# A change to a kernel

A Trainium2 kernel in raw Bass. Each change is traced through the code before it is run; then its result is given, and at the end why.

## The inputs

From the reference program:

~~~python
D_MODEL = 1024
BATCH = 1
SEQ = 256
DEPTH = 1
GRID_W = 64
CTX_LEN = 256
N_MOD = 6
EPS = 1e-6
MLA_HEADS = 4
MLA_Q_RANK = 256
MLA_KV_RANK = 128
MLA_NOPE = 128
MLA_ROPE = 64
MLA_V = 128
MLA_QK = MLA_NOPE + MLA_ROPE
ROPE_AXIS = MLA_ROPE // 2
ROPE_BASE = 10000.0
Q_BLOCK = 128
ML_HEADS = 4
ML_QK = 64
ML_V = 128
ML_CHUNK = 64
CONV_W = 3
FGATE_BIAS_LO = 3.0
FGATE_BIAS_HI = 6.0
MLA_COLS = MLA_Q_RANK + MLA_KV_RANK + MLA_ROPE
ML_COLS = 2 * ML_HEADS * ML_QK + 2 * ML_HEADS * ML_V + 4 * ML_HEADS
IN_COLS = MLA_COLS + ML_COLS
MIX_WIDTH = MLA_HEADS * MLA_V + ML_HEADS * ML_V
PEER_HEADS = 8
N_KEYS = 128
N_EXPERTS = N_KEYS * N_KEYS
PEER_DK = 256
PEER_DKH = PEER_DK // 2
PEER_TOPK = 16
PEER_BLOCK = 128
DEPTH_2 = 2
HEAD_DIM = 64
N_ATTN_HEADS = 8
ATTN_WIDTH = N_ATTN_HEADS * HEAD_DIM
DILATED_PATTERNS = ((128, 1), (512, 4), (2048, 16))
ROPE_THETA = 10000.0
NEG_INF = -1e30
N_DELTA_HEADS = 4
DELTA_DK = 128
DELTA_DV = 128
DELTA_K_WIDTH = N_DELTA_HEADS * DELTA_DK
def setup_inputs(seed=0):
    out = dict(first_inputs(seed))
    for name, value in second_inputs(seed + 1).items():
        if name != "x":
            out[name + "_2"] = value
    return out
def setup_inputs(seed=0):
    import zlib
    import numpy as np
    out = dict(_drawn_inputs(seed))
    spreads = {}
    factors = {'g_norm1': 8.0,
     'g_cq': 8.0,
     'g_ckv': 8.0,
     'g_qn': 8.0,
     'g_kn': 8.0,
     'b_igate': 64.0,
     'g_mlstm': 51.064,
     'g_norm2': 22.992,
     'ffn_conv_b_2': 26.751,
     'dn_norm_w_2': 8.0,
     'norm_pre_mix_2': 4.618,
     'norm_post_mix_2': 7.254,
     'norm_pre_ffn_2': 5.313,
     'norm_post_ffn_2': 7.549}
    for name, (base, spread) in spreads.items():
        noise = np.random.default_rng([zlib.crc32(name.encode()), seed]).standard_normal(out[name].shape)
        drawn = base * np.exp(spread * noise) if base else spread * noise
        out[name] = __import__('jax').numpy.asarray(drawn.astype(out[name].dtype))
    for name, factor in factors.items():
        out[name] = (out[name] * factor).astype(out[name].dtype)
    return out
~~~

## The kernel

This version passes the check below. Parts that the changes do not touch are left out, as marked.

~~~python
from contextlib import ExitStack
import numpy as np
import concourse.bass as bass
from concourse import mybir
F32 = mybir.dt.float32
U32 = mybir.dt.uint32
ALU = mybir.AluOpType
ACT = mybir.ActivationFunctionType
AX = mybir.AxisListType
P = 128
D = 1024
KT = D // P
SEQ, CTX = 256, 256
ALL = SEQ + CTX
EPS = 1e-6
# ... lines 16 to 24 left out
DH = 4
# ... lines 26 to 33 left out
IDENT = 0
# ... lines 35 to 43 left out
BASE = NCONST
# ... lines 45 to 90 left out
def program(nc, a, out):
    with ExitStack() as ctx:
        sems = {}
        def sem(name):
            if name not in sems:
                sems[name] = ctx.enter_context(nc.semaphore(name))
            return sems[name]
        X = ctx.enter_context(nc.sbuf_tensor("residual", [P, 2, D], F32))
        XT = ctx.enter_context(nc.sbuf_tensor("activations_T", [P, KT * ALL], F32))
        RING = ctx.enter_context(nc.sbuf_tensor("weight_ring", [P, WSLOTS, SLOT], F32))
# ... lines 101 to 104 left out
        PS = ctx.enter_context(nc.psum_tensor("psum", [P, 8, 512], F32))
# ... lines 106 to 119 left out
        ident = v(IDENT, P)
# ... lines 121 to 205 left out
        XTP = v(0, KT, SEQ, of=XT)
# ... lines 207 to 212 left out
        Z2 = v(BASE + 5120, 2, 512)
# ... lines 214 to 217 left out
        TQ = v(BASE + 9216, 3, 2, 512)
# ... lines 219 to 221 left out
        TI = v(C0, 8, P)
        TU = v(C0 + 1024, 8, P)
# ... lines 224 to 242 left out
        TB = [v(at_, 3, 4, 2 * P) for at_ in (BASE + 2048, C0 + 8192)]
# ... lines 244 to 246 left out
        ASUM2 = [v(BASE + 3072, 4, P), v(BASE + 3584, 4, P), v(2048, 4, P, of=XT), v(2560, 4, P, of=XT)]
        CVT = [v(at_, 3, 4, 2 * P) for at_ in (BASE + 9216, C0, BASE + 9216)]
        CVB = [v(at_, 2, 2, SEQ) for at_ in (C0 + 6656, C0 + 5120, C0 + 6656)]
        VP1, VP5, VP35, VU2, VU3 = (v(C0 + 11264 + 256 * n, 2, P) for n in range(5))
# ... lines 251 to 263 left out
        SS, MS, RS, HALF, MX, SM, RC, MN = (small(32) for _ in range(8))
# ... lines 265 to 277 left out
        AE, GT, BT, GC, ST1, ST2 = small(4), *(small(2, 4) for _ in range(5))
# ... lines 279 to 334 left out
        for L in range(DEPTH):
# ... lines 336 to 347 left out
        for L in range(DEPTH):
# ... lines 349 to 362 left out
        d_full, d_free, a_full, a_free = sem("d_full"), sem("d_free"), sem("a_full"), sem("a_free")
        block = ctx.enter_context(nc.Block())
        @block.tensor
        def _(pe):
            mm, turn = nc.tensor.matmul, nc.tensor.transpose
            c = {"d": 0, "a": 0, "w": 0}
            def bank_d():
                c["d"] += 1
                if c["d"] > 4:
                    pe.wait_ge(d_free, c["d"] - 4)
                return PS[:, (c["d"] - 1) % 4, :]
            def bank_a():
                c["a"] += 1
                if c["a"] > 4:
                    pe.wait_ge(a_free, c["a"] - 4)
                return PS[:, 4 + (c["a"] - 1) % 4, :]
# ... lines 379 to 383 left out
            def was_read(ring, back=0):
                last_read[ON_PE[c["w"] - 1 - back]] = (ring, c[ring])
# ... lines 386 to 780 left out
            for L in range(DEPTH):
# ... lines 782 to 789 left out
                def row_products(bank, half, tiles, k0, t0, columns, j0, f0):
                    e = slice(half * 256, half * 256 + 256)
                    for k in range(4):
                        ins = mm(bank[:, e], tiles[:, k0 + k, t0:t0 + P], columns[:, j0 + k, f0:f0 + 256], start=k == 0, stop=k == 3)
                    return ins
# ... lines 795 to 822 left out
                def attend():
# ... lines 824 to 832 left out
                    if 1 <= h <= PAIRS:
                        pe.wait_ge(sem("at_p"), PAIRS * L + h)
                        for e in range(2):
                            o = bank_a()
                            for s in range(3):
                                ins = turn(o[:, s * P:(s + 1) * P], ETMP[:, (h - 1) % 2, e, s, :], ident)
                            ins.then_inc(a_full, 1)
                        turned.append(c["a"])
                    if h >= 2:
                        h -= 2
                        pe.wait_ge(a_free, turned[h])
                        o = bank_a()
# ... lines 845 to 852 left out
                t1, t2, t4 = (V2T[:, n, :, :] for n in range(3))
                o = bank_d()
                row_products(o, 0, XTP, 0, 0, w, 0, 0)
                row_products(o, 1, XTP, 4, 0, w, 4, 0).then_inc(d_full, 1)
                m["values"] = c["d"]
# ... lines 858 to 864 stand in the diff
                    for g in range(2):
                        o = bank_a()
                        for q in range(4):
                            f, i = 2 * g + q // 2, q % 2
                            ins = turn(o[:, q * P:(q + 1) * P], QKR[:, wh, i, f * P:(f + 1) * P], ident)
# ... lines 870 to 872 left out
                row_products(o, 0, ASUM2[1], 0, 0, t2, 0, 0)
                row_products(o, 1, ASUM2[2], 0, 0, w, 0, 256).then_inc(d_full, 1)
                o = bank_d()
                row_products(o, 0, XTP, 4, P, t4, 0, 0).then_inc(d_full, 1)
                was_read("d")
                pe.wait_ge(a_free, m["qkt"])
                attend()
                zw = weights(520)
                o = bank_a()
                for k in range(KT):
                    g = 32 * (k % 4)
                    ins = mm(o[g:g + 32, 0:SEQ], zw[:, k, 488:520], XTP[:, k, :], start=k < 4, stop=k >= 4)
                ins.then_inc(a_full, 1)
                m["ba_groups"] = c["a"]
                def rates():
                    pe.wait_ge(sem("four_ready"), 1)
                    pe.wait_ge(a_free, m["ba_groups"])
                    o = bank_a()
# ... lines 891 to 900 left out
                def decays_spread():
                    pe.wait_ge(d_free, m["gc"])
                    for g in range(2):
                        o = bank_d()
                        for q in range(4):
                            h, i = 2 * g + q // 2, q % 2
                            ins = turn(o[:, q * P:(q + 1) * P], GC[:, i, h:h + 1].to_broadcast([P, P]), ident)
                        ins.then_inc(d_full, 1)
                m["tq"] = []
                def columns_turned(wh):
                    pe.wait_ge(sem("cv_silu"), 6 * L + 2 * wh + 2)
                    for i in range(2):
                        o = bank_a()
                        for h in range(DH):
                            ins = turn(o[:, h * P:(h + 1) * P], CV[:, wh * 4 + h, i * P:(i + 1) * P], ident)
                        ins.then_inc(a_full, 1)
                        m["tq"].append(c["a"])
                m["conv"] = []
                for b in range(3):
                    w = weights(512)
                    t1, t2, t4 = (CVT[b][:, n, :, :] for n in range(3))
                    o = bank_d()
                    products(o, 0, 0, 0, w, XTP[:, 0:4, 0:P])
                    products(o, 1, 4, 0, w, XTP[:, 4:8, 0:P]).then_inc(d_full, 1)
                    m["conv"].append(c["d"])
# ... lines 926 to 932 stand in the diff
                    attend()
                    if b == 2:
# ... lines 935 to 962 stand in the diff
                    b, i = next(piece)
                    o = bank_d()
                    for k in range(4):
                        ins = mm(o, MIX2[:, k, i * P:(i + 1) * P], wout[b][:, k, :], start=k == 0, stop=k == 3)
                    ins.then_inc(d_full, 1)
                pe.wait_ge(sem("bt_ready"), L + 1)
                for i in range(2):
                    o = bank_a()
                    for h in range(DH):
                        ins = turn(o[:, h * P:(h + 1) * P], ST2[:, i, h:h + 1].to_broadcast([P, P]), ident)
# ... lines 973 to 977 left out
                def by_keys(F, pieces=((0, 0), (1, 1), (1, 0))):
                    for i, j in pieces:
                        o = bank_d()
                        for h in range(DH):
# ... lines 982 to 985 left out
                pe.wait_ge(sem("t_init"), L + 1)
# ... lines 987 to 996 left out
                def below(lv, half):
                    if lv == 1:
                        pe.wait_ge(sem("am_second"), 2 * L + half + 1)
                    elif lv < 6:
                        pe.wait_ge(sem("am_ready"), 4 * L + lv - 1)
# ... lines 1002 to 1042 left out
                pe.wait_ge(sem("vb_ready"), L + 1)
# ... lines 1044 to 1105 left out
                for b in range(FBLK):
# ... lines 1107 to 1124 left out
                    if b:
                        made = 4 * fast_block(L, b)
                        t1, t2, t4 = (TB[b % 2][:, n, :, :] for n in range(3))
                        o = bank_d()
                        products(o, 0, 0, 0, w, XTP[:, 0:4, 0:P])
                        products(o, 1, 4, 0, w, XTP[:, 4:8, 0:P]).then_inc(d_full, 1)
# ... lines 1131 to 1135 left out
                        products(o, 1, 0, 0, t1, ASUM[0]).then_inc(d_full, 1)
# ... lines 1137 to 1142 left out
                        products(o, 0, 0, 0, t4, XTP[:, 4:8, P:2 * P]).then_inc(d_full, 1)
# ... lines 1144 to 1196 left out
        def _(sp):
# ... lines 1198 to 1203 left out
            def first_load(b):
                for k in range(4):
                    dst, src = first_piece(b, k)
                    sp.dma_start(dst, src).then_inc(sem(f"first_in{b}_{k}"), 16)
# ... lines 1208 to 1211 left out
            sp.dma_start(BROW[:, :], ba[:, 0:2 * D].to_broadcast([2, 2 * D])).then_inc(sem("brow_in"), 16)
# ... lines 1213 to 1215 left out
            sp.dma_start(ident, a["consts"][:, IDENT:IDENT + P]).then_inc(sem("ident_in"), 16)
# ... lines 1217 to 1223 left out
            sp.dma_start(GB[:, :], a["gate_bias"].to_broadcast([P, 16])).then_inc(sem("small_in"), 16)
# ... lines 1225 to 1228 left out
            sp.dma_start(AB2[:, :, :], a["decay"].to_broadcast([P, 16]).rearrange("p (l n) -> p l n", l=DEPTH)).then_inc(sem("small_in"), 16)
# ... lines 1230 to 1232 left out
            for dst, piece in ((MODB[:, 0, :], 2), (MODB[:, 1, :], 3), (MODB[:, 2, :], 4), (MODB[:, 3, :], 5)):
                sp.dma_start(dst, ba[:, piece * D:(piece + 1) * D].to_broadcast([P, D])).then_inc(sem("modb_in"), 16)
# ... lines 1235 to 1248 left out
        def _(pool):
            nc.gpsimd.memset(HALF[:, :], -0.5).then_inc(sem("half"), 1)
            pool.wait_ge(sem("half"), 1)
            norm = iter(range(1, 100))
            def rsqrt(n, lo=0):
                pool.wait_ge(sem("ms_ready"), next(norm))
                nc.gpsimd.tensor_tensor(RS[:, lo:n], MS[:, lo:n], HALF[:, lo:n], ALU.pow).then_inc(sem("rs_ready"), 1)
# ... lines 1256 to 1258 left out
            for lo, hi, name in ((0, QR, "g_cq"), (QR, QR + KVR, "g_ckv"), (384, 576, "g_qn"), (576, 768, "g_kn")):
                pool.dma_start(GAIN[:, lo:hi], a[name].to_broadcast([P, hi - lo])).then_inc(sem("gain_in"), 16)
            pool.dma_start(GOUT[:, :], a["g_mlstm"].to_broadcast([P, 512])).then_inc(sem("gout_in"), 16)
# ... lines 1262 to 1305 left out
            for L in range(DEPTH):
# ... lines 1307 to 1319 left out
                for lv in range(2, 6):
                    if lv == 2:
                        pool.wait_ge(d_free, m["level"][0])
                    if lv > 2:
                        pool.wait_ge(d_full, m["level"][lv - 2])
                    nc.gpsimd.tensor_tensor(AM[:, lv % 2, :, :], AT[:, 0:2, :, :].rearrange("p s h j -> p (s h) j"),
                                            level[:, lv, :].unsqueeze(1).to_broadcast([P, 8, P]), ALU.mult).then_inc(sem("am_ready"), 1)
# ... lines 1327 to 1352 left out
        def _(act):
            af = nc.scalar.activation
            c = {"a": 0}
            def full():
                c["a"] += 1
                act.wait_ge(a_full, c["a"])
                return PS[:, 4 + (c["a"] - 1) % 4, :]
            def squares(jobs):
# ... lines 1361 to 1364 left out
                ins.then_inc(sem("ss_ready"), 1)
# ... lines 1366 to 1370 left out
            ins.then_inc(sem("ss_ready"), 1)
# ... lines 1372 to 1391 left out
            ins.then_inc(sem("ss_ready"), 1)
# ... lines 1393 to 1404 left out
            for f in range(4):
                n = at["ml_qk"][f]
                act.wait_ge(d_full, n)
                act.mul(qkf[f], PS[:, (n - 1) % 4, 0:SEQ if f < 2 else ALL], CONVW[:, f, 1:2]).then_inc(sem("centre_tap"), 1)
# ... lines 1409 to 1454 left out
            def head_squares(i, hp, o):
# ... lines 1456 to 1461 left out
                if hp:
                    act.drain().then_inc(sem("ss_ready"), 1)
# ... lines 1464 to 1501 left out
            for n, (i, hp) in enumerate(BATCHES[:3]):
                exponentials(n)
                mla()
                if n == 2:
# ... lines 1506 to 1510 left out
                    ins.then_inc(sem("ss_ready"), 1)
# ... lines 1512 to 1527 left out
            def output_taken():
                for b in range(2):
                    n = at["out1"] - 1 + b
                    act.wait_ge(d_full, n)
                    act.copy(MIX1[b], PS[:, (n - 1) % 4, :]).then_inc(d_free, 1)
            coming = {4: output_taken, 5: lambda: scores(0, 1), 24: lambda: queries(0, 2), 31: lambda: scores(0, 2),
                      38: lambda: h2_turned(1), 46: lambda: queries(0, 3), 54: lambda: scores(0, 3), 12: lambda: pick_exp(1), 29: lambda: pick_exp(2)}
            def turned(i):
                for h in range(2):
                    o = full()
                    act.copy(XTP[:, 4 * h:4 * h + 4, i * P:(i + 1) * P], o.rearrange("p (k t) -> p k t", k=4)).then_inc(a_free, 1)
            for n in range(2 * PICKS):
# ... lines 1540 to 1577 left out
                act.mul(DIAG[:, j % ND, :], ident, PICKW[:, i, m:m + 1]).then_inc(sem("diag"), 1)
            for L in range(DEPTH):
# ... lines 1580 to 1586 left out
                part = "p (g t) -> p g t"
                act.wait_ge(d_full, m["values"])
                act.copy(VP1, PS[:, (m["values"] - 1) % 4, 0:256].rearrange(part, g=2)).then_inc(sem("cv_copy"), 1)
                act.wait_ge(d_full, m["values"] + 1)
                act.copy(VP5, PS[:, m["values"] % 4, 256:512].rearrange(part, g=2)).then_inc(sem("cv_copy"), 1)
# ... lines 1592 to 1622 left out
                def column_squares(wh):
                    for i in range(2):
                        o = full()
                        for h in range(DH):
                            n = wh * 8 + i * 4 + h
                            act.drain()
# ... lines 1629 to 1635 stand in the diff
                            ins = act.mul(CV[:, n, :], CVB[b][:, f, g, :], CW2[:, L, n, 3:4])
                        ins.then_inc(sem("cv_tap"), 1)
                for b in range(3):
# ... lines 1639 to 1645 stand in the diff
                    if b == 0:
                        o = full()
                        ob = o[:, 0:16].rearrange("p (i n) -> p i n", i=2)
                        act.copy(BT[:, :, :], ob[:, :, 0:4])
                        act.copy(ST1[:, :, :], ob[:, :, 4:8]).then_inc(a_free, 1)
# ... lines 1651 to 1655 left out
                    if b == 1:
                        act.wait_ge(sem("sp_in"), L + 1)
                        af(ST2[:, :, :], ST1[:, :, :], ACT.Abs)
                        af(AE[:, :], AB2[:, L, 0:4], ACT.Exp)
                        af(BT[:, :, :], BT[:, :, :], ACT.Exp, scale=-1.0)
                        act.drain()
                        af(ST2[:, :, :], ST2[:, :, :], ACT.Exp, scale=-1.0).then_inc(sem("sp_exp"), 1)
                        attend()
                        act.wait_ge(sem("sp_plus1"), L + 1)
                        af(ST2[:, :, :], ST2[:, :, :], ACT.Ln).then_inc(sem("sp_ln"), 1)
                        silus(0, 2)
                    if b == 2:
                        column_squares(0)
                silus(2, 4)
                def columns_turned(wh):
# ... lines 1671 to 1692 stand in the diff
                    act.copy(T[:, 4 * half:4 * half + 4, :], o[:, 0:4 * width].rearrange("p (h j) -> p h j", h=4)).then_inc(a_free, 1)
                for half in range(2):
                    heads_of(TW, half, 64)
                for lv in range(1, 6):
                    for half in range(2):
                        heads_of(TU, half, P)
                        if lv < 5:
# ... lines 1700 to 1703 left out
                for i in range(2):
                    o = full()
                    squares([(v(C0 + 3072 + (4 * i + h) * P, P), o[:, h * P:(h + 1) * P], i * 4 + h) for h in range(DH)])
# ... lines 1707 to 1714 left out
                def halves(i, half):
                    for h in range(2):
                        e = slice(h * 512, h * 512 + 512)
                        ins = af(YSQ[:, e], half(h), ACT.Square, accum_out=SS[:, 16 + 2 * i + h:17 + 2 * i + h])
                    ins.then_inc(sem("ss_ready"), 1)
# ... lines 1720 to 1737 left out
                for b in range(FBLK):
                    if b:
                        first = m["fast"][b]
                        act.wait_ge(d_full, first)
                        act.copy(CP1, PS[:, (first - 1) % 4, 0:2 * P].rearrange("p (g t) -> p g t", g=2)).then_inc(sem("fast_copy"), 1)
                        act.wait_ge(d_full, first + 1)
                        act.copy(CP5, PS[:, first % 4, 2 * P:4 * P].rearrange("p (g t) -> p g t", g=2)).then_inc(sem("fast_copy"), 1)
# ... lines 1745 to 1766 left out
                act.copy(CQ1, PS[:, 4 + m["acc"] % 4, :]).then_inc(sem("out_copied"), 1)
                out_squares(0, 0, 1)
                act.wait_ge(sem("acc_full"), 4 * L + 4)
                act.copy(CQ5, PS[:, 4 + (m["acc"] + 3) % 4, :]).then_inc(sem("out_copied"), 1)
                out_squares(0, 1, 2).then_inc(sem("ss_ready"), 1)
# ... lines 1772 to 1778 left out
                out_squares(1, 0, 4).then_inc(sem("ss_ready"), 1)
# ... lines 1780 to 1783 left out
        def _(dve):
            tt, ts, stt, ttr = nc.vector.tensor_tensor, nc.vector.tensor_scalar, nc.vector.scalar_tensor_tensor, nc.vector.tensor_tensor_reduce
            copy = nc.vector.tensor_copy
            c = {"d": 0, "norm": 0}
            def full():
                c["d"] += 1
                dve.wait_ge(d_full, c["d"])
                return PS[:, (c["d"] - 1) % 4, :]
            def mean_of(parts):
                c["norm"] += 1
                dve.wait_ge(sem("ss_ready"), c["norm"])
                for lo, hi, width in parts:
                    ins = ts(MS[:, lo:hi], SS[:, lo:hi], 1.0 / width, EPS, ALU.mult, ALU.add)
                ins.then_inc(sem("ms_ready"), 1)
            def rsqrt_of_mean(parts):
                mean_of(parts)
                dve.wait_ge(sem("rs_ready"), c["norm"])
            def bcast(ap, at_, shape):
                return ap.unsqueeze(at_).to_broadcast(shape)
# ... lines 1803 to 1830 left out
            def tokens_normed(lo, hi):
                rsqrt_of_mean([(lo, hi, D)])
                for n in range(lo, hi):
                    ts(HN[:, n, :], X[:, n, :] if n < 2 else XC[:, n - 2, :], RS[:, n:n + 1], None, ALU.mult).then_inc(sem("hn_ready"), 1)
            def tokens_scaled(which, e, ready):
                for k in range(5):
                    ts(XTv[:, k, e], XTv[:, k, e], MSC[:, k, which:which + 1], MSH[:, k, which:which + 1], ALU.mult, ALU.add).then_inc(sem(ready), 1)
# ... lines 1838 to 1859 left out
            tt(FOUR, FOUR, ident[:, 120:128], ALU.add).then_inc(sem("four_ready"), 1)
# ... lines 1861 to 1884 left out
            tt(LT2[:, :, :], GATE[:, :, 8:16], bcast(GB[:, 8:16], 1, [P, 4, 8]), ALU.add).then_inc(sem("fx_ready"), 1)
# ... lines 1886 to 1901 left out
            dve.wait_ge(sem("rs_ready"), c["norm"])
# ... lines 1903 to 1937 left out
            def mla_probabilities():
                u = next(mla_early, None)
                if u is not None:
# ... lines 1941 to 1943 left out
                    ts(EXPS[:, (u - 1) % 2, :], EXPS[:, (u - 1) % 2, :], RC[:, u - 1:u], None, ALU.mult).then_inc(sem("mla_p"), 1)
            def mla():
                u = next(mla_step)
                if u < 8:
# ... lines 1948 to 1951 left out
                    ts(MX[:, u:u + 1], MN[:, u:u + 1], -float(QK) ** -0.5, None, ALU.mult).then_inc(sem("mla_max"), 1)
# ... lines 1953 to 1958 left out
            ts(LT1[:, :, :], LT1[:, :, :], 1.0, None, ALU.add).then_inc(sem("lf_plus1"), 1)
# ... lines 1960 to 1972 left out
            def gate(i):
                dve.wait_ge(sem("rs_ready"), c["norm"])
# ... lines 1975 to 1981 left out
            def h2_end(i):
                dve.wait_ge(sem("rs_ready"), c["norm"])
                dve.drain()
                for h in range(2):
                    e = slice(h * 512, h * 512 + 512)
                    stt(H2[i][:, e], H2[i][:, e], RS[:, i:i + 1], MODB[:, 1, e], ALU.mult, ALU.add).then_inc(sem("h2_ready"), 1)
# ... lines 1988 to 2006 left out
            def search(k):
# ... lines 2008 to 2042 left out
                tt(gw, BEST[:, 0:n, :], BEST[:, 0:n, 0:1].to_broadcast([P, n, TOPK]), ALU.subtract).then_inc(sem("best_ready"), 1)
            def pick_softmax(k):
# ... lines 2045 to 2052 left out
                tt(gw, gw, bcast(SUM2[:, 0:n], 2, [P, n, TOPK]), ALU.mult).then_inc(sem("g_pick"), 1)
            def pre_norm(i, loads):
# ... lines 2055 to 2058 left out
                ts(HN2[:, i, :], HN2[:, i, :], RS[:, i:i + 1], None, ALU.mult).then_inc(sem("hn2_ready"), 1)
            def post_norm(i, weighted_by_gain):
                c["norm"] += 1
                dve.wait_ge(sem("ss_ready"), c["norm"])
                ts(MS[:, i:i + 1], SS[:, 16 + 2 * i:17 + 2 * i], 1.0 / D, EPS, ALU.mult, ALU.add)
                dve.drain()
                stt(MS[:, i:i + 1], SS[:, 17 + 2 * i:18 + 2 * i], 1.0 / D, MS[:, i:i + 1], ALU.mult, ALU.add).then_inc(sem("ms_ready"), 1)
                weighted_by_gain()
                dve.wait_ge(sem("rs_ready"), c["norm"])
                dve.drain()
                stt(X[:, i, :], MON[:, i, :], RS[:, i:i + 1], X[:, i, :], ALU.mult, ALU.add).then_inc(sem("x_ready"), 1)
# ... lines 2070 to 2080 left out
            def add_row(n):
# ... lines 2082 to 2086 left out
                if n in opened:
                    ts(ACC, row, w, None, ALU.mult).then_inc(sem("v_added"), 1)
# ... lines 2089 to 2098 left out
            for n, (i, hp) in enumerate(BATCHES):
# ... lines 2100 to 2113 left out
                ts(FLO[:, :], FLO[:, :], 88.0, None, ALU.min).then_inc(sem("ml_max"), 1)
# ... lines 2115 to 2144 left out
                if n == 2:
# ... lines 2146 to 2157 left out
                    dve.wait_ge(sem("ss_ready"), c["norm"])
                    ts(MS[:, 0:1], SS[:, 16:17], 1.0 / D, EPS, ALU.mult, ALU.add)
                    dve.drain()
                    stt(MS[:, 0:1], SS[:, 17:18], 1.0 / D, MS[:, 0:1], ALU.mult, ALU.add).then_inc(sem("ms_ready"), 1)
# ... lines 2162 to 2177 left out
            for n in range(2 * PICKS):
# ... lines 2179 to 2213 left out
                if n == AHEAD - 4:
                    dve.wait_ge(sem("rs_ready"), c["norm"])
                    ts(HN2[:, 0, :], HN2[:, 0, :], RS[:, 0:1], None, ALU.mult).then_inc(sem("hn2_ready"), 1)
# ... lines 2217 to 2241 left out
            for L in range(DEPTH):
# ... lines 2243 to 2247 left out
                def quarter_sums(w, t1, t2, t4, done):
                    b11, b12, b21, b22 = (w[:, k:k + 4, f:f + 256] for k in (0, 4) for f in (0, 256))
                    tt(t1, b12, b11, ALU.subtract).then_inc(done, 1)
                    dve.drain()
                    yield
                    tt(b12, b22, b12, ALU.subtract).then_inc(done, 1)
                    tt(t2, b22, t1, ALU.subtract).then_inc(done, 1)
                    dve.drain()
                    yield
                    tt(t4, t2, b21, ALU.subtract).then_inc(done, 1)
# ... lines 2258 to 2267 left out
                def block_of(n, width=512):
                    n = ON_PE[at["mix_w"][L] + n]
                    dve.wait_ge(sem(f"w_in{SLOTS[n]}"), landed[n])
                    return slot8(SLOTS[n], width)
                def conv_weight_sums(b):
                    w = block_of(2 + b)
                    yield from quarter_sums(w, *(CVT[b][:, n, :, :] for n in range(3)), sem("cv_sums"))
                part = "p (g t) -> p g t"
                def first_sums(c11, copied, count):
                    o = full()
                    dve.wait_ge(copied, count + 1)
                    dve.drain()
                    tt(c11, o[:, 2 * P:4 * P].rearrange(part, g=2), VP1, ALU.add).then_inc(d_free, 1)
                    o = full()
                    dve.wait_ge(copied, count + 2)
                    tt(VP35, o[:, 0:2 * P].rearrange(part, g=2), VP5, ALU.add).then_inc(d_free, 1)
                def last_sums(c12, c21, c22, done):
                    o = full()
                    tt(VU2, o[:, 0:2 * P].rearrange(part, g=2), VP1, ALU.add)
                    dve.drain()
                    tt(VU3, o[:, 2 * P:4 * P].rearrange(part, g=2), VU2, ALU.add).then_inc(d_free, 1)
                    tt(c12, VU2, VP35, ALU.add)
                    dve.drain()
                    tt(c22, VU3, VP5, ALU.add)
                    o = full()
                    tt(c21, VU3, o[:, 0:2 * P].rearrange(part, g=2), ALU.subtract).then_inc(d_free, 1)
                    dve.drain().then_inc(done, 1)
                for i in range(2):
                    if i == 1:
                        token_sums(ASUM2, m["mixer_turned"], sem("x_sums"))
                        for _ in quarter_sums(block_of(0), *(V2T[:, n, :, :] for n in range(3)), sem("cv_sums")):
                            pass
                    for wh in range(2):
# ... lines 2301 to 2306 left out
                        tt(q.rearrange("p (h e) -> p h e", h=AH), o.rearrange("p h f e -> p h (f e)"), bcast(rope2[:, 0, i, :], 1, [P, AH, AD]), ALU.mult).then_inc(d_free, 1)
# ... lines 2308 to 2312 left out
                def probabilities():
                    h = next(early, None)
                    if h is not None:
# ... lines 2316 to 2319 left out
                        for e in range(2):
                            for i in range(2):
                                t = ETMP[:, h % 2, e, i:1 + 2 * i, :]
                                ins = ts(t, t, RC[:, n + 2 * e + i:n + 2 * e + i + 1], None, ALU.mult)
                        ins.then_inc(sem("at_p"), 1)
                def attend():
                    h = next(step)
                    if h < PAIRS:
# ... lines 2328 to 2331 left out
                                seg, m = slice(i * P, (1 + 2 * i) * P), n + 2 * e + i
                                ins = ttr(out=ETMP[:, h % 2, e, i:1 + 2 * i, :].rearrange("p s q -> p (s q)"), in0=o[:, seg], in1=v(DILM + i * P, (i + 1) * P),
                                          scale=float(AD) ** -0.5, scalar=-3e38, op0=ALU.add, op1=ALU.max, accum_out=MN[:, m:m + 1])
                            ins.then_inc(d_free, 1)
# ... lines 2336 to 2342 stand in the diff
                    dve.wait_ge(sem("consts_late"), 16)
                attend()
                def convolved_group(g):
                    dve.wait_ge(sem("cv_tap"), 6 * L + g + 1)
# ... lines 2347 to 2351 left out
                            dve.drain()
                    ins.then_inc(sem("cv_done"), 1)
                dve.wait_ge(a_free, m["qkt"])
                weight_sums = conv_weight_sums(1)
# ... lines 2356 to 2362 stand in the diff
                        next(weight_sums)
                        next(weight_sums)
                    else:
                        convolved_group(2 * b - 2)
                    if b == 1:
                        dve.wait_ge(sem("sp_exp"), L + 1)
                        ts(ST2[:, :, :], ST2[:, :, :], 1.0, None, ALU.add).then_inc(sem("sp_plus1"), 1)
                        ts(ST1[:, :, :], ST1[:, :, :], 0.0, None, ALU.max)
                        ts(BT[:, :, :], BT[:, :, :], 1.0, None, ALU.add)
                        dve.drain()
                        nc.vector.reciprocal(BT[:, :, :], BT[:, :, :])
# ... lines 2374 to 2379 left out
                    last_sums(cb[:, :, 1, 0:P], cb[:, :, 0, P:SEQ], cb[:, :, 1, P:SEQ], sem("cv_added"))
                    if b == 0:
# ... lines 2382 to 2384 left out
                        tt(ST1[:, :, :], ST1[:, :, :], bcast(AB2[:, L, 4:8], 1, [P, 2, 4]), ALU.add).then_inc(sem("sp_in"), 1)
                    if b == 1:
                        attend()
                        all_of(conv_weight_sums(2))
                        dve.wait_ge(sem("sp_ln"), L + 1)
# ... lines 2390 to 2400 stand in the diff
                    o = full()
                    copy(MO1[:, i, b * 512:(b + 1) * 512], o).then_inc(d_free, 1)
                for g in range(2):
                    o = full().rearrange("p (h i j) -> p h i j", h=2, i=2)
                    for hh in range(2):
                        h = 2 * g + hh
                        stt(DEC[:, h, 0, :], o[:, hh, 0, :], GC[:, 0, h:h + 1], v(DECM, P), ALU.subtract, ALU.subtract)
                        stt(DEC[:, h, 1, :], o[:, hh, 1, :], GC[:, 1, h:h + 1], v(DECM, P), ALU.subtract, ALU.subtract)
# ... lines 2409 to 2430 stand in the diff
                    o = full()
                    tt(AT[:, seg, :, :], o.rearrange("p (h j) -> p h j", h=4), BROWS[:, (seg + 1) // 2, :, :], ALU.mult).then_inc(d_free, 1)
                dve.drain()
# ... lines 2434 to 2438 left out
                for half in range(2):
                    tt(AM[:, 0, 4 * half:4 * half + 4, :], AT[:, half, :, :], bcast(level[:, 0, :], 1, [P, DH, P]), ALU.mult).then_inc(sem("am_first"), 1)
                for half in range(2):
                    tt(AM[:, 1, 4 * half:4 * half + 4, :], AT[:, half, :, :], bcast(level[:, 1, :], 1, [P, DH, P]), ALU.mult).then_inc(sem("am_second"), 1)
# ... lines 2443 to 2448 stand in the diff
                        z = Z2[:, lv - 3, :].rearrange("p (h e) -> p h e", h=DH)
                        tt(z, z, bcast(DNW[:, L, :], 1, [P, DH, P]), ALU.mult)
                    for half in range(2):
                        s = slice(4 * half, 4 * half + 4)
                        if lv == 0:
                            o = full()
                            tt(TU[:, s, :], TU[:, s, :], AM[:, 0, s, :], ALU.subtract)
                            tt(TI[:, s, :], TI[:, s, :], o.rearrange("p (h j) -> p h j", h=4), ALU.subtract).then_inc(d_free, 1)
                            continue
                        o = full()
                        if lv < 6:
                            for side in SIDES:
                                diagonal = TI[side, s, side]
                                ins = tt(diagonal, diagonal, o[side, 0:256].rearrange("p (h j) -> p h j", h=4), ALU.subtract)
                            ins.then_inc(d_free, 1)
                        else:
                            corner = TU[0:64, s, 64:P]
                            tt(corner, corner, o[0:64, 0:256].rearrange("p (h j) -> p h j", h=4), ALU.subtract).then_inc(d_free, 1)
                    for seg, at_seg in ((0, 0), (1, 2)) if lv == 0 else ((2, 1),) if lv == 1 else ():
                        o = full()
                        tt(QKDT[:, :, at_seg, :], o.rearrange("p (h j) -> p h j", h=4), DEC[:, :, seg, :], ALU.mult).then_inc(d_free, 1)
                    if lv == 2:
                        tt(AT[:, 2, :, :], AT[:, 2, :, :], DEC[:, :, 2, :], ALU.mult)
                        dve.drain().then_inc(sem("qkd_ready"), 1)
                    if 0 < lv < 6:
# ... lines 2474 to 2478 left out
                for e in pairs:
                    o = full()
                    tt(TQ[:, 2, 1, e], TQ[:, 2, 1, e], o[:, 0:2 * P], ALU.subtract).then_inc(d_free, 1)
# ... lines 2482 to 2484 left out
                for i in range(2):
                    n = m["o"][i]
                    c["norm"] += 1
                    dve.wait_ge(sem("ss_ready"), c["norm"])
                    stt(MS[:, 4 * i:4 * i + 4], SS[:, 4 * i:4 * i + 4], 1.0 / P, MS[:, 16 + 4 * i:20 + 4 * i], ALU.mult, ALU.add).then_inc(sem("ms_ready"), 1)
                    dve.wait_ge(sem("rs_ready"), c["norm"])
# ... lines 2491 to 2512 left out
                def column_sums(b):
                    copied = 2 * fast_block(L, b)
                    part = "p (g t) -> p g t"
# ... lines 2516 to 2518 left out
                    tt(CB[:, :, 0, 0:P], o[:, 2 * P:4 * P].rearrange(part, g=2), CP1, ALU.add).then_inc(d_free, 1)
                    o = full()
                    dve.wait_ge(sem("fast_copy"), copied + 2)
                    tt(CP35, o[:, 0:2 * P].rearrange(part, g=2), CP5, ALU.add).then_inc(d_free, 1)
# ... lines 2523 to 2525 left out
                    tt(CU3, o[:, 2 * P:4 * P].rearrange(part, g=2), CU2, ALU.add).then_inc(d_free, 1)
# ... lines 2527 to 2530 left out
                    tt(CB[:, :, 0, P:SEQ], CU3, o[:, 0:2 * P].rearrange(part, g=2), ALU.subtract).then_inc(d_free, 1)
                    dve.drain().then_inc(sem("fast_sums"), 1)
                def weight_sums(b):
                    n = ON_PE[at["ffn_w"][L] + b]
                    w = slot8(SLOTS[n], 512)
                    t1, t2, t4 = (TB[b % 2][:, j, :, :] for j in range(3))
# ... lines 2537 to 2540 left out
                    tt(t1, b12, b11, ALU.subtract).then_inc(sem("w_sums"), 1)
                    dve.drain()
                    tt(b12, b22, b12, ALU.subtract).then_inc(sem("w_sums"), 1)
                    tt(t2, b22, t1, ALU.subtract).then_inc(sem("w_sums"), 1)
                    dve.drain()
                    tt(t4, t2, b21, ALU.subtract).then_inc(sem("w_sums"), 1)
                def out_weight_sums(b):
# ... lines 2548 to 2557 left out
                    tt(t4, t2, b21, ALU.subtract).then_inc(sem("ow_sums"), 1)
# ... lines 2559 to 2616 left out
                tt(COUT[:, 0, 0:512], PS[:, 4 + (m["acc"] + 1) % 4, :], CQ1, ALU.add).then_inc(sem("out_sums"), 1)
# ... lines 2618 to 2670 left out
~~~

## The check

Each version is built for the chip and then run in the instruction-level simulator with its race detector on. The run must end, and the outputs must be finite and agree with the reference within bounds. A version can fail by a data race, a semaphore race, a deadlock, NaN or inf, wrong values, a read of memory that it has not written, or a refusal by the build. The simulator fills memory that was never written with NaN and refuses most reads of bytes that still belong to an earlier tile. The race detector takes semaphore waits and drains, with what follows from them, as order. Queue order serves between TensorE's matmuls and transposes, except in the row-tile case below; on another engine it does not order a compute instruction's write after an earlier compute instruction's read, whatever the distance. It also counts as data races, when nothing orders them, two engines on one PSUM bank and 32-partition quadrant, reads included; two matmuls from different row tiles of one tiling mode into one bank and quadrant; and two Pool instructions in which different Q7 cores both read or both write the same 16 partitions, the cores being counted from each operand's start partition. A wait on an engine's compute instruction covers its earlier compute instructions. Most reads of SBUF or PSUM bytes last written under another tensor's name are refused, padding included.

## Change 1, to the kernel above

~~~diff
--- before.py
+++ after.py
@@ -858,7 +858,7 @@
                 o = bank_d()
                 pe.wait_ge(sem("x_sums"), L + 1)
                 row_products(o, 0, ASUM2[3], 0, 0, w, 4, 256)
-                pe.wait_ge(sem("cv_sums"), 16 * L + 4)
+                pe.wait_ge(sem("cv_sums"), 20 * L + 4)
                 row_products(o, 1, ASUM2[0], 0, 0, t1, 0, 0).then_inc(d_full, 1)
                 for wh in range(2):
                     pe.wait_ge(sem("rot2"), 2 * L + wh + 1)
@@ -926,7 +926,7 @@
                     o = bank_d()
                     pe.wait_ge(sem("x_sums"), L + 1)
                     products(o, 0, 4, 256, w, ASUM2[3])
-                    pe.wait_ge(sem("cv_sums"), 16 * L + 4 * b + 5)
+                    pe.wait_ge(sem("cv_sums"), 20 * L + 4 * b + 5)
                     products(o, 1, 0, 0, t1, ASUM2[0]).then_inc(d_full, 1)
                     if b == 0:
                         rates()
@@ -935,28 +935,36 @@
                         columns_turned(0)
                         decays_summed()
                     o = bank_d()
-                    pe.wait_ge(sem("cv_sums"), 16 * L + 4 * b + 7)
+                    pe.wait_ge(sem("cv_sums"), 20 * L + 4 * b + 7)
                     products(o, 0, 0, 0, t2, ASUM2[1])
                     products(o, 1, 0, 256, w, ASUM2[2]).then_inc(d_full, 1)
                     m["conv"].append(c["d"])
                     o = bank_d()
-                    pe.wait_ge(sem("cv_sums"), 16 * L + 4 * b + 8)
+                    pe.wait_ge(sem("cv_sums"), 20 * L + 4 * b + 8)
                     products(o, 0, 0, 0, t4, XTP[:, 4:8, P:2 * P]).then_inc(d_full, 1)
                     was_read("d")
                     if b < 2:
                         attend()
-                    else:
-                        decays_spread()
-                def z_columns(i):
-                    o = bank_a()
-                    for k in range(KT):
-                        ins = mm(o, XTP[:, k, i * P:(i + 1) * P], zw[:, k, 0:512], start=k == 0, stop=k == KT - 1)
-                    ins.then_inc(a_full, 1)
                 columns_turned(1)
-                z_columns(0)
+                t1, t2, t4 = (CVT[1][:, n, :, :] for n in range(3))
+                o = bank_d()
+                row_products(o, 0, XTP, 0, 0, zw, 0, 0)
+                row_products(o, 1, XTP, 4, 0, zw, 4, 0).then_inc(d_full, 1)
+                m["z"] = c["d"]
+                o = bank_d()
+                row_products(o, 0, ASUM2[3], 0, 0, zw, 4, 256)
+                pe.wait_ge(sem("cv_sums"), 20 * L + 17)
+                row_products(o, 1, ASUM2[0], 0, 0, t1, 0, 0).then_inc(d_full, 1)
+                o = bank_d()
+                pe.wait_ge(sem("cv_sums"), 20 * L + 19)
+                row_products(o, 0, ASUM2[1], 0, 0, t2, 0, 0)
+                row_products(o, 1, ASUM2[2], 0, 0, zw, 0, 256).then_inc(d_full, 1)
+                was_read("d", 3)
+                o = bank_d()
+                pe.wait_ge(sem("cv_sums"), 20 * L + 20)
+                row_products(o, 0, XTP, 4, P, t4, 0, 0).then_inc(d_full, 1)
                 columns_turned(2)
-                z_columns(1)
-                was_read("a", 3)
+                decays_spread()
                 wout = [weights(512), weights(512)]
                 piece = iter([(b, 0) for b in range(2)])
                 def project():
@@ -1629,7 +1637,7 @@
                             ins = af(v(C0 + 3072 + n * P, P), o[:, h * P:(h + 1) * P], ACT.Square, accum_out=SS[:, n:n + 1])
                         ins.then_inc(a_free, 1)
                 def taps(b):
-                    act.wait_ge(sem("cv_added"), 4 * L + b + 2)
+                    act.wait_ge(sem("cv_added"), 5 * L + b + 2)
                     for g in range(2):
                         for f in range(2):
                             n = 4 * b + 2 * g + f
@@ -1639,7 +1647,7 @@
                     n = m["conv"][2 * b]
                     part = "p (g t) -> p g t"
                     act.wait_ge(d_full, n)
-                    act.wait_ge(sem("cv_added"), 4 * L + b + 1)
+                    act.wait_ge(sem("cv_added"), 5 * L + b + 1)
                     act.copy(VP1, PS[:, (n - 1) % 4, 0:2 * P].rearrange(part, g=2)).then_inc(sem("cv_copy"), 1)
                     act.wait_ge(d_full, n + 1)
                     act.copy(VP5, PS[:, n % 4, 2 * P:4 * P].rearrange(part, g=2)).then_inc(sem("cv_copy"), 1)
@@ -1671,22 +1679,26 @@
                     for i in range(2):
                         o = full()
                         act.copy(TQ[:, wh, i, :], o).then_inc(a_free, 1)
-                def z_columns(i):
-                    o = full()
-                    act.copy(Z2[:, i, :], o).then_inc(a_free, 1)
                 taps(2)
                 column_squares(1)
                 act.drain().then_inc(sem("ss_ready"), 1)
+                act.wait_ge(d_full, m["z"])
+                act.wait_ge(sem("cv_added"), 5 * L + 4)
+                act.copy(VP1, PS[:, (m["z"] - 1) % 4, 0:256].rearrange(part, g=2)).then_inc(sem("cv_copy"), 1)
+                act.wait_ge(d_full, m["z"] + 1)
+                act.copy(VP5, PS[:, m["z"] % 4, 256:512].rearrange(part, g=2)).then_inc(sem("cv_copy"), 1)
                 silus(4, 6)
-                z_columns(0)
+                act.wait_ge(d_full, m["z"] + 3)
+                for T in (TI, TU):
+                    ins = act.copy(T[:, :, :], ident.unsqueeze(1).to_broadcast([P, 8, P]))
+                ins.then_inc(sem("t_init"), 1)
                 columns_turned(2)
                 act.wait_ge(sem("dec_in"), L + 1)
                 af(DEC[:, :, :, :], DEC[:, :, :, :], ACT.Exp).then_inc(sem("dec_exp"), 1)
-                z_columns(1)
                 for i in range(2):
                     o = full()
                     act.copy(BROWS[:, i, :, :], o.rearrange("p (h j) -> p h j", h=4)).then_inc(a_free, 1)
-                act.drain()
+                act.wait_ge(sem("cv_added"), 5 * L + 5)
                 af(Z2[:, :, :], Z2[:, :, :], ACT.Silu).then_inc(sem("z_silu"), 1)
                 def heads_of(T, half, width):
                     o = full()
@@ -2336,7 +2348,7 @@
                         dve.drain()
                         ts(MX[:, n:n + 4], MN[:, n:n + 4], -1.0, None, ALU.mult).then_inc(sem("at_max"), 1)
                 v2 = [[V2[:, i, h * 256:(h + 1) * 256].rearrange(part, g=2) for h in range(2)] for i in range(2)]
-                first_sums(v2[0][0], sem("cv_copy"), 8 * L)
+                first_sums(v2[0][0], sem("cv_copy"), 10 * L)
                 all_of(conv_weight_sums(0))
                 last_sums(v2[0][1], v2[1][0], v2[1][1], sem("cv_added"))
                 if L == 0:
@@ -2356,7 +2368,7 @@
                 for b in range(3):
                     cb = CVB[b]
                     probabilities()
-                    first_sums(cb[:, :, 0, 0:P], sem("cv_copy"), 8 * L + 2 * b + 2)
+                    first_sums(cb[:, :, 0, 0:P], sem("cv_copy"), 10 * L + 2 * b + 2)
                     if b < 2:
                         attend()
                     if b == 0:
@@ -2390,11 +2402,23 @@
                         tt(ST1[:, :, :], ST1[:, :, :], ST2[:, :, :], ALU.add)
                         dve.drain()
                         stt(GT[:, :, :], ST1[:, :, :], -1.0, bcast(AE[:, :], 1, [P, 2, 4]), ALU.mult, ALU.mult).then_inc(sem("g_ready"), 1)
-                for T in (TI, TU):
-                    ins = copy(T[:, :, :], bcast(ident, 1, [P, 8, P]))
-                ins.then_inc(sem("t_init"), 1)
+                for _ in quarter_sums(block_of(1, 520), *(CVT[1][:, n, :, :] for n in range(3)), sem("cv_sums")):
+                    pass
                 for g in (4, 5):
                     convolved_group(g)
+                z2 = [[Z2[:, i, h * 256:(h + 1) * 256].rearrange(part, g=2) for h in range(2)] for i in range(2)]
+                first_sums(z2[0][0], sem("cv_copy"), 10 * L + 8)
+                c["norm"] += 1
+                dve.wait_ge(sem("ss_ready"), c["norm"])
+                ts(MS[:, 0:16], SS[:, 0:16], EPS, None, ALU.add).then_inc(sem("ms_ready"), 1)
+                dve.drain()
+                ts(MS[:, 16:24], MS[:, 0:8], EPS * P, None, ALU.mult)
+                last_sums(z2[0][1], z2[1][0], z2[1][1], sem("cv_added"))
+                key_rates = RS[:, 8:16].rearrange("p (i h) -> p i h", i=2)
+                dve.wait_ge(sem("rs_ready"), c["norm"])
+                tt(ST1[:, :, :], BT[:, :, :], key_rates, ALU.mult)
+                dve.drain()
+                tt(ST2[:, :, :], ST1[:, :, :], key_rates, ALU.mult).then_inc(sem("bt_ready"), 1)
                 share = iter([(b, 0) for b in range(2)])
                 def projected():
                     b, i = next(share)
@@ -2409,22 +2433,6 @@
                         ins = ts(DEC[:, h, 2, :], o[:, hh, 1, :], GC[:, 0, h:h + 1], None, ALU.subtract)
                     ins.then_inc(d_free, 1)
                 dve.drain().then_inc(sem("dec_in"), 1)
-                c["norm"] += 1
-                dve.wait_ge(sem("ss_ready"), c["norm"])
-                ts(MS[:, 0:16], SS[:, 0:16], EPS, None, ALU.add).then_inc(sem("ms_ready"), 1)
-                dve.drain()
-                ts(MS[:, 16:24], MS[:, 0:8], EPS * P, None, ALU.mult)
-                key_rates = RS[:, 8:16].rearrange("p (i h) -> p i h", i=2)
-                dve.wait_ge(sem("rs_ready"), c["norm"])
-                tt(ST1[:, :, :], BT[:, :, :], key_rates, ALU.mult)
-                dve.drain()
-                tt(ST2[:, :, :], ST1[:, :, :], key_rates, ALU.mult).then_inc(sem("bt_ready"), 1)
-                dve.wait_ge(a_free, m["tq"][5])
-                for i in range(2):
-                    for h in range(DH):
-                        e = TQ[:, 2, i, h * P:(h + 1) * P]
-                        ins = ts(e, e, ST1[:, i, h:h + 1], None, ALU.mult)
-                ins.then_inc(sem("vb_ready"), 1)
                 projected()
                 dve.wait_ge(a_free, m["brows"])
                 for seg in range(3):
@@ -2443,6 +2451,15 @@
                 projected()
                 dve.drain()
                 for lv in range(7):
+                    if lv == 0:
+                        dve.wait_ge(sem("t_init"), L + 1)
+                    if lv == 5:
+                        dve.wait_ge(a_free, m["tq"][5])
+                        for i in range(2):
+                            for h in range(DH):
+                                e = TQ[:, 2, i, h * P:(h + 1) * P]
+                                ins = ts(e, e, ST1[:, i, h:h + 1], None, ALU.mult)
+                        ins.then_inc(sem("vb_ready"), 1)
                     if lv in (3, 4):
                         dve.wait_ge(sem("dnw_in"), 16)
                         dve.wait_ge(sem("z_silu"), L + 1)
~~~

### Trace

1. Hunks in order.
   - PE values: the `cv_sums` base goes from 16L to 20L.
   - PE conv: the same rebase at the t1, t2 and t4 waits. `z_columns` is replaced by four d-ring banks for z using `CVT[1]`, `ASUM2` and `zw`; `was_read("d", 3)` stands after the third of them; `decays_spread` moves behind `columns_turned(2)`.
   - ACT: `cv_added` base 5L. `VP1`/`VP5` copies are added for z, `t_init` moves here, and the Z2 Silu waits `cv_added` 5L+5.
   - DVE: `cv_copy` base 10L. `quarter_sums(block_of(1, 520), ...)` is added, z sums go into Z2, and norm/`bt_ready` move earlier. The TI/TU fill is removed, `vb_ready` moves to lv 5, and a `t_init` wait is added at lv 0.

2. `cv_sums` counts. `quarter_sums` increments at t1, b12, t2 and t4, so four per call. With L=0: values 1-4, conv blocks 5-8, 9-12 and 13-16, z 17-20. PE waits for conv b=0 are 5, 7, 8; for b=2 they are 13, 15, 16; for z they are 17, 19, 20. L=1 starts at 20, and its values wait is 24. All match.

3. `cv_added` and `cv_copy`. `last_sums` runs five times per L: values 1, conv 2-4, z 5. `taps(2)` waits 4, the z `VP1` copy waits 4, and the Silu waits 5. `cv_copy` has 2+6+2 = 10 increments; z uses base 8 and waits 9 and 10. The `dve.drain().then_inc(done, 1)` of conv b=2 covers the last reads of VP1 and VP5 before ACT rewrites them.

4. z arithmetic. First bank: XTP 0-3 with b11 and XTP 4-7 with b21. Second: `ASUM2[3]` with b22 and `ASUM2[0]` with t1. Third: `ASUM2[1]` with t2 and `ASUM2[2]` with the changed b12. Fourth: XTP 4-7, tokens 128-255, with t4. These are the values block's operands, and `z2` has the layout of `v2`. b12 is rewritten in place at increment 18, and its PE read follows wait 19. Values agree.

5. Does rewriting b12 of `zw` (k 0-3, columns 256-511) hit the earlier `zw[:, k, 488:520]` matmul? Columns 488-511 overlap. That matmul precedes all conv products on PE, and DVE has taken conv b=2 through `full()` on `d_full` before the new sums. A wait on a PE instruction covers its earlier ones, so this is ordered.

6. PSUM banks for z. ACT reads half 0 of bank z and half 1 of bank z+1, while DVE waits `copied` 9 and 10 before touching each. That keeps the two engines off one bank and quadrant, which the Trainium skill's PSUM page makes an error even for two reads. PE reuse waits `d_free` c-4, incremented by DVE after the ACT copies. No collision.

7. `CVT[1]` covers C0 to C0+3071; TI and TU cover C0 to C0+2047. Can ACT's fill overwrite t1 or t2 while PE reads? ACT has `act.wait_ge(d_full, m["z"] + 3)`, the fourth z bank, so every t read is done. DVE's writes of t1 and t2 reach ACT through PE's 19 and 20 waits. The squares scratch starts at C0+3072, hence disjoint. DVE takes TI behind `dve.wait_ge(sem("t_init"), L + 1)` at lv 0.

8. Deadlock trace.
   - PE: `columns_turned(1)` needs cv_silu 4, from `silus(2, 4)`, then z1-z4 need cv_sums 17-20. Their bank waits fall on conv-era banks, which DVE frees without z.
   - ACT: taps(2), squares, the z copies (needing z and z+1), `silus(4, 6)`, then z+3.
   - PE: `columns_turned(2)` needs cv_silu 6, available then; then `decays_spread`.
   - DVE: z, norm, then the decays. The d-ring orders on PE and DVE agree: z four, decays two, projections. No cycle is visible.

9. `vb_ready` at lv 5: DVE first waits `m["tq"][5]`, and ST1 was written by DVE before the `bt_ready` increment and later drains. The increment comes before the lv 5 `full()`. The PE lines between the levels and that wait are left out.

10. Release of the `zw` slot. `was_read` stores `last_read[ON_PE[c["w"] - 1 - back]] = (ring, c[ring])`. The PE order is block 0, zw, then three conv blocks, so back=3 names zw. The stored count is that of the third z bank, m["z"]+2. PE indeed reads zw last there. Does anyone else read zw later?

11. DVE does: `tt(t4, t2, b21, ALU.subtract).then_inc(done, 1)` reads b21 = zw[:, 4:8, 0:256] and only then raises increment 20. The third z bank waits only `20 * L + 19`, the t2 increment; wait 20 stands behind `was_read`. In the values, `row_products(o, 0, XTP, 4, P, t4, 0, 0).then_inc(d_full, 1)` comes before `was_read("d")`, and conv has the same order. There the recorded count implies that t4 was formed.

12. Does some other wait before the third z bank cover the t4 subtraction? Its `bank_d` waits `d_free` m["z"]-2, a conv b=2 bank that DVE freed before the z sums. `columns_turned(1)` needs only cv_silu 4, from groups 0-3, also before. The groups 4 and 5 that follow the sums are waited on in `columns_turned(2)`, later. So `d_full` at m["z"]+2 does not imply that DVE has read b21.

13. The sync loader that uses `last_read` is left out. If it waits on the ring's full semaphore, which marks PE's own reads, the next weight DMA into zw's slot may overwrite b21 unordered with the t4 read. The DMA page says semaphore waits sit on the issuing sequencer, so only that wait protects the slot. If it waits on `d_free`, DVE's free of bank three in `last_sums` would cover t4. `last_read` recorded on PE, and the placement after t4 everywhere else, point to the full semaphore.

14. Remaining places. The removed `act.drain()` preceded a Silu of ACT-written Z2; Z2 is now DVE-written and waited at cv_added 5, which a drain raises. BROWS keeps its `a_free` increment. Occupants of Z2 before its earlier write are in left-out lines.

15. Weighing. Counts, banks, arithmetic and progress hold. The outstanding fault is the slot release one product too early: DVE's read of b21 in zw against the reloading DMA. The race detector judges it by order rather than by timing, so it would be reported on any run. The forecast is a data race, with the doubt resting on the unseen loader wait.

Verdict before the run: it fails with a data race (chance of passing: 27 in 100).

### Result

The version failed with a data race.

~~~text
RaceCondition: Single-core race (core 0)
WRITE(weight_ring) without proper synchronization with prior op READ(weight_ring) which is DVE instruction #1506, but this WRITE is only synchronized with DVE instructions through #1505. The current op is SDMA packets on HWDGE queue of SP (qSPDynamicHW) engines 0,1,2,3,4,5,6,7,8,9,10,11,12,13,14,15 (#67 on engine 0).
Prior Instruction I-13318 : DVE TensorTensor out=[dt.float32@arena_set+17168:[[28248, 128], [1, 1024]]] in=[dt.float32@arena_set+16144:[[28248, 128], [1, 1024]], dt.float32@weight_ring_set+10400:[[16640, 128], [520, 4], [1, 256]]] op=AluOpType.subtract  update:S[cv_sums]++1
Current Instruction I-5659 :  SP DMACopy wait:S[d_full]>=106 out=[dt.float32@weight_ring_set+8320:[[16640, 128], [512, 8], [1, 256]]] in=[dt.float32@in_ffn_w_in_2_set+256:[[5632, 128], [720896, 8], [1, 256]]] queue=qSPDynamicHW mode=Copy oob_is_err=True cce_op=AluOpType.bypass single_packet=False ant_dge_precooked=True  update:S[w_in2]+=16
~~~

## Trying a fix

Steps 10 to 13 found it. DVE #1506 reads b21 at `weight_ring`+10400 (8320 + 4*520) for `t4`; SP's `w_in2` load waits `d_full` 106, which covers only #1505. Recording the fourth z bank, behind the `20 * L + 20` wait, supplies the order.

~~~diff
--- before.py
+++ after.py
@@ -960,8 +960,8 @@
                 row_products(o, 0, ASUM2[1], 0, 0, t2, 0, 0)
                 row_products(o, 1, ASUM2[2], 0, 0, zw, 0, 256).then_inc(d_full, 1)
-                was_read("d", 3)
                 o = bank_d()
                 pe.wait_ge(sem("cv_sums"), 20 * L + 20)
                 row_products(o, 0, XTP, 4, P, t4, 0, 0).then_inc(d_full, 1)
+                was_read("d", 3)
                 columns_turned(2)
                 decays_spread()
~~~

The slot's `d_full` count rises by one, to the product that waits for the `t4` increment, so the load follows the read of b21. `back=3` still names zw, since no `weights` call lies between. None of the four z products needs a weight block requested later, so the later release should close no cycle. The risk is a second fault hidden by the first, likely over an unseen occupant of `Z2` or the moved decays. Chance of passing: 84 in 100.

The patched version passed the check.

The run confirms that the load now follows DVE's read of b21, and that no second fault was waiting behind it; the patched version was not run on a chip. The patch cures the fault. It gives up only that the slot could be released one product earlier, and every product of the change stays. The forecast's occupants of `Z2` rested on left-out lines.

## Why change 1 failed

The deciding rule comes from the message and the code: a load into a weight slot is ordered behind the slot's readers only by the semaphore waits that its issuing sequencer has passed, so these waits together have to imply DVE's last read of the slot as well as PE's. Here the wait on the PE count has to imply both. The Trainium skill's DMA page puts that wait on the issuing sequencer. Before the change these lines were protected because DVE never read `zw`: only PE matmuls did. On a chip the DMA could overwrite b21 before the read and spoil t4; how often was not measured.

The trace in hindsight. The forecast was right. Steps 10 to 12 decided it, and they hold.

Step 13 rested on the left-out loader and inferred that it waits on the full semaphore. The message settles that: the load waits on `d_full`. Steps 9 and 14 left doubts on unseen lines: the PE lines between the levels and the wait for `vb_ready`, and the earlier occupants of Z2. The patched version leaves both as they were and passed, so the checker found no fault there. The trace named no second fault, and the run showed none.

To carry over. When a weight slot read only by PE gains in-place sums on DVE, check that the next DMA into the slot is ordered behind DVE's last read of it, not merely behind PE's own last read. The PE count that releases the slot may come after a wait on that DVE read, or the loader may wait for DVE as well.
